# A change to a kernel

A Trainium2 kernel in raw Bass. Each change is traced through the code before it is run; then its result is given, and at the end why.

## The inputs

From the reference program:

~~~python
D_MODEL = 1024
BATCH = 1
SEQ = 256
DEPTH = 1
CHUNK = 64
Q_BLOCK = 128
A_HEADS = 8
A_HEAD_DIM = D_MODEL // 16
A_WIDTH = A_HEADS * A_HEAD_DIM
POOL_WINDOWS = (2, 4, 8, 16)
POOL_GROUPS = len(POOL_WINDOWS)
POOL_WIDTH = D_MODEL // 4
POOL_GROUP_DIM = POOL_WIDTH // POOL_GROUPS
CONV_WIDTH = D_MODEL // 4
CONV_K = 3
N_BRANCH = 3
MIX_WIDTH = A_WIDTH + POOL_WIDTH + CONV_WIDTH
D_FF = 4 * D_MODEL
RMS_EPS = 1e-6
NEG_INF = -1e30
IN_COLS = 3 * A_WIDTH + A_HEADS + POOL_WIDTH + 3 * CONV_WIDTH + N_BRANCH * D_MODEL
MIX_WIDTH_2 = D_MODEL
HEAD_DIM = 64
A_WIDTH_2 = D_MODEL // 4
B_WIDTH = D_MODEL // 2
C_WIDTH = D_MODEL // 4
A_HEADS_2 = A_WIDTH_2 // HEAD_DIM
B_HEADS = B_WIDTH // HEAD_DIM
C_GROUPS = C_WIDTH // HEAD_DIM
IN_COLS_2 = 2 * A_WIDTH_2 + 3 * B_WIDTH + 2 * C_WIDTH
CHUNK_2 = 128
MOBA_BLOCK = 256
MOBA_TOPK = 3
Q_BLK = 64
CONV_WIDTH_2 = 31
MEM_LEN = 256
X_HEADS = 4
X_HEAD_DIM = D_MODEL // X_HEADS
D_FF_2 = 4 * D_MODEL
EPS = 1e-6
def setup_inputs(seed=0):
    out = dict(first_inputs(seed))
    for name, value in second_inputs(seed + 1).items():
        if name != "x":
            out[name + "_2"] = value
    return out
def setup_inputs(seed=0):
    import zlib
    import numpy as np
    out = dict(_drawn_inputs(seed))
    spreads = {}
    factors = {'g_mix_post': 2.904,
     'g_ff_pre': 2.889,
     'g_ff_post': 3.222,
     'b_f': 64.0,
     'pool_scale': 2.904,
     'gate_ln_g_2': 14.076,
     'gate_ln_b_2': 35.165,
     'b_s_2': 25.903,
     'b_dw_2': 3.026,
     'conv_gn_b_2': 20.365,
     'conv_gn_g_2': 4.137,
     'post_ffn_g_2': 2.732}
    for name, (base, spread) in spreads.items():
        noise = np.random.default_rng([zlib.crc32(name.encode()), seed]).standard_normal(out[name].shape)
        drawn = base * np.exp(spread * noise) if base else spread * noise
        out[name] = __import__('jax').numpy.asarray(drawn.astype(out[name].dtype))
    for name, factor in factors.items():
        out[name] = (out[name] * factor).astype(out[name].dtype)
    return out
~~~

## The kernel

This version passes the check below. Parts that the changes do not touch are left out, as marked.

~~~python
from contextlib import ExitStack
import numpy as np
import concourse.bass as bass
import concourse.mybir as mybir
from concourse.alu_op_type import AluOpType as ALU
F32 = mybir.dt.float32
F32R = mybir.dt.float32r
ACT = mybir.ActivationFunctionType
AX = mybir.AxisListType
P = 128
D = 1024
S = 256
NT = S // P
KD = D // P
UK = 2
UN = 512
RING = 4
NEG = -1e30
EPS = 1e-6
NH, DH = 8, 64
XD = 256
WINDOWS = (2, 4, 8, 16)
TAPS3, TAPS31 = 3, 31
FF_STEPS = 8
FF_LEAD, FF_NEXT, FF_BANKS = (0,), (2, 6), (0, 2)
CUTS = ((0, P), (P, P + S))
DMA = 16
MIX_B_BANKS, Q2_BANKS = (0, 2), (2, 4)
FL_LO = 32
BLOCK = 32
FOLD_BANK = 7
GATE_M, GATE_F = range(2)
ROWS = (("b_ada", 2), ("g_mix_post", 0), ("b_ada", 5), ("g_ff_post", 0))
SMALL_LOADS = 5
COLUMNS = (("c", 8), ("mem_g_2", 8), ("g_mix_pre", 8), ("b_ada", 48), ("g_ff_pre", 8), ("pre_mix_g_2", 8),
           ("pre_x_g_2", 8), ("pre_ffn_g_2", 8), ("w_dw_2", 62), ("conv_w", 6), ("pool_scale", 2), ("b_dw_2", 2),
           ("conv_gn_g_2", 2), ("conv_gn_b_2", 2), ("gate_ln_g_2", 2), ("gate_ln_b_2", 2))
COL_AT = dict(zip([n for n, _ in COLUMNS], np.cumsum([0] + [k for _, k in COLUMNS]).tolist()))
N_COLS = sum(k for _, k in COLUMNS)
G_MEM, G_MIX, B_ADA, G_FF, G_MIX2, G_X2, G_FF2 = (COL_AT[n] for n in (
    "mem_g_2", "g_mix_pre", "b_ada", "g_ff_pre", "pre_mix_g_2", "pre_x_g_2", "pre_ffn_g_2"))
W_DW, W_CONV, C_POOL, C_BDW, C_GNG, C_GNB, C_LNG, C_LNB = (COL_AT[n] for n in (
    "w_dw_2", "conv_w", "pool_scale", "b_dw_2", "conv_gn_g_2", "conv_gn_b_2", "gate_ln_g_2", "gate_ln_b_2"))
FIRST, MIX_B, GATES = 0, 16, 20
BRANCH, OUT, MEM_KE, FF1 = 44, 52, 60, 62
MEM_K0, GLU2, Q2, K2, MEM_K1, GELU2, V2, MEM_V0 = 126, 130, 134, 138, 142, 144, 148, 152
OUT2, MEM_V1, XQ, XO, FF2 = 156, 164, 168, 176, 184
UNITS = 248
# ... lines 49 to 55 stand in the diff
XO_AHEAD = 4
# ... lines 57 to 63 stand in the diff
    return a % ADA_RING if a < ADA_LATE else (2, 4, 5)[(a - ADA_LATE) % 3]
def ada_loads(a):
    return sum(1 for b in range(a + 1) if ada_slot(b) == ada_slot(a))
def ada_before(a):
    return max((b for b in range(a) if ada_slot(b) == ada_slot(a)), default=None)
def unit_sources(t):
    def unit(w, r0, c0):
        return w[bass.ds(r0, UK * P), bass.ds(c0, UN)].rearrange("(k p) n -> p k n", p=P)
    def tall(w, c0):
        return [w[bass.ds(j * 2 * UK * P, 2 * UK * P), bass.ds(c0, S)].rearrange("(k p) n -> p k n", p=P) for j in range(2)]
    def slab(w, c0):
        return [unit(w, j * UK * P, c0) for j in range(RING)]
    def feed_forward(w1, w2):
        def back(i):
            return [unit(w2, i * UN + (q % 2) * UK * P, (q // 2) * UN) for q in range(RING)]
        units = slab(w1, 0)
        for i in range(FF_STEPS - 1):
            units += slab(w1, (i + 1) * UN) + back(i)
        return units + back(FF_STEPS - 1)
    units = []
    w_in = t["w_in"][0]
    for k in range(KD):
        rows = w_in[bass.ds(k * P, P), :]
        units += [rows[:, c:c + 2 * w].rearrange("p (a n) -> p a n", n=w)[:, :, 0:UN]
                  for c, w in ((0, UN), (2 * UN, UN + NH))]
    for s in range(1, 8):
        units += slab(w_in, 3 * NH * DH + NH + s * UN)
    for w in (t["w_branch"][0], t["w_out"][0]):
        units += slab(w, 0) + slab(w, UN)
    w_in2, w_xkv = t["w_in_2"][0], t["w_xkv_2"][0]
    units += tall(w_xkv, UN)
    units += feed_forward(t["w_ff1"][0], t["w_ff2"][0])
    units += slab(w_xkv, 0)
    for c0 in (2048, 512, 1024):
        units += slab(w_in2, c0)
    units += tall(w_xkv, UN + S) + slab(w_in2, 0) + slab(w_in2, 1536) + slab(w_xkv, 2 * UN)
    units += [unit(t["w_out_2"][0], k * UK * P, n * UN) for n, k in OUT2_ORDER]
    units += slab(w_xkv, 3 * UN)
    units += slab(t["w_xq_2"][0], 0) + slab(t["w_xq_2"][0], UN)
    units += [unit(t["w_xo_2"][0], k * UK * P, n * UN) for n, k in XO_ORDER]
    units += feed_forward(t["w_ff1_2"][0], t["w_ff2_2"][0])
    assert len(units) == UNITS
    return units
def ada_source(t, a):
    if a < ADA_FIRST:
        return t["w_ada_T"][bass.ds((D if a % 2 == 0 else 0) + a // 2 * P, P), :]
    if ADA_COLS <= a < ADA_LATE:
        return t["w_ada_T"][bass.ds(2 * D + (a - ADA_COLS) * P, P), :]
    k, c = (a - ADA_FIRST) % KD, (2 if a < ADA_COLS else 5) * D
    return t["w_ada"][0][bass.ds(k * P, P), c:c + D]
def gate_bank(c):
    return 2 * ((c + 1) % 2) if c else 6
def as_f32(ap):
    return ap.bitcast(F32)
def two(buf, k):
    return buf[:, k:k + 2, :]
def pair(buf, k):
    return buf[:, k:k + 2].rearrange("p a s -> p (a s)")
class Count:
    def __init__(self, sem, base):
        self.sem, self.base = sem, base
    def at(self, n):
        return self.sem, self.base + n
class Shared:
    def __init__(self, new, names):
        self.sems, self.n = {name: new(name) for name in names}, dict.fromkeys(names, 0)
    def stage(self, name, per):
        base = self.n[name]
        self.n[name] += per
        return Count(self.sems[name], base)
class Turn:
    NAMES = ("norm_squares", "norm_rstd", "normed", "turned", "turned_hi", "turned_lo", "norm_made")
    def __init__(self, shared, scaled_first, halves=(1, 1), made=0, by_tile=False):
        self.halves = halves
        self.squares = shared.stage("norm_squares", NT)
        self.rstd = shared.stage("norm_rstd", NT if scaled_first else 1)
        self.normed = shared.stage("normed", sum(halves) if scaled_first else 0)
        self.turned = shared.stage("turned", 0 if by_tile else KD // 2)
        self.hi = shared.stage("turned_hi", 0 if by_tile else KD)
        self.lo = shared.stage("turned_lo", 0 if by_tile else KD)
# ... lines 144 to 168 left out
class Attention:
    NAMES = ("scores", "logits_read", "logit_max", "exp", "exp_recip", "prob", "prob_turned", "probT",
             "attended", "attended_hi", "attended_br")
    def __init__(self, shared):
        (self.scores, self.logits, self.max, self.exp, self.recip, self.prob, self.turned, self.probT, self.out,
         self.br_hi, self.br) = (shared.stage(name, 4) for name in self.NAMES)
class Signals:
    def __init__(self, new):
# ... lines 177 to 207 left out
        self.att1, self.att2, self.cross = Attention(attentions), Attention(attentions), Attention(attentions)
# ... lines 209 to 242 left out
class Memory:
    def __init__(self, nc, ctx):
# ... lines 245 to 343 left out
        self.turned1 = [probT[:, :, 0:384]] * 4
# ... lines 345 to 378 left out
def sp_program(nc, t, out, m, s):
# ... lines 380 to 386 left out
    def load_ada(a):
        slot = ada_slot(a)
        if ada_before(a) is not None:
# ... lines 390 to 413 left out
def act_program(nc, t, m, s):
# ... lines 415 to 426 left out
    def square_sum(turn, tt, src, junk=m.junk):
# ... lines 428 to 433 left out
    def gain_hi(turn, gain, dst, pairs=range(KD // 2), ps=m.chunk_ps, single=None):
        for b in pairs:
            act.wait_ge(*turn.turned.at(b + 1))
# ... lines 437 to 440 left out
    def shifted_hi(turn, gain, shift):
        for k in range(KD):
            if k % 2 == 0:
                act.wait_ge(*turn.turned.at(k // 2 + 1))
# ... lines 445 to 491 left out
    def take_both(a, g, b, turned):
        act.wait_ge(*a.turned.at(g + 1))
        act.copy(turned, m.banks[:, b:b + 2, 0:384]).then_inc(a.probT.sem, 1)
# ... lines 495 to 513 left out
    def affine_chunk(k):
# ... lines 515 to 518 left out
        else:
            act.wait_ge(*s.xm.turned.at(1))
        affine(s.xm, k, m.h_f32[:, k, :] if k else m.x_ps(0))
    def x_copy(b):
        act.wait_ge(*s.xm.turned.at(b + 1))
# ... lines 524 to 568 left out
    def attention1(step):
        for g, at in enumerate(ATT1_AT):
            if step == at + 1:
                exponentials(s.att1, g, m.soft1[g])
            if step == at + 2:
                normalize(s.att1, g, m.soft1[g])
            if step == at + 4:
                take_both(s.att1, g, 6, m.turned1[g])
            if step == at + 5:
                attended_hi(s.att1, g, 6, g)
    for j in range(RING):
# ... lines 580 to 582 left out
        if j == ADA_UNIT - RING - MIX_B:
            ada_begin()
        attention1(j)
    for c in range(6):
        for j in range(RING):
# ... lines 588 to 595 left out
            if i == ATT1_AT[2] + 4 - RING:
# ... lines 597 to 621 left out
    for j in range(2 * RING):
        after(BRANCH + j)
        if j < NT:
            if j == 0:
                act.wait_ge(s.mem_in, DMA)
                act.wait_ge(*s.att1.scores.at(4))
# ... lines 628 to 658 left out
    def feed_forward(f, post, beside=None):
        def hidden_hi(j, w2_end, tile0):
            if w2_end is not None:
# ... lines 662 to 680 left out
        for q in range(RING):
            if f is s.ff2 and q == 0:
                act.wait_ge(s.tile0_out, 1)
                act.copy(pair(m.hid, 0), bank[0][:, :]).then_inc(s.tile_out, 1)
            if f is s.ff2 and q == 3:
                take_half(u + RING, 1, pair(m.hid, 2), s.tile_out)
            after(u + q)
        if f is s.ff2:
            squares(s.ff2t, s.post_x)
        if f is s.ff1:
# ... lines 691 to 693 left out
        for i in range(FF_STEPS - 1):
            last = i == FF_STEPS - 2
            for q in range(RING):
                after(u + q)
                if f is s.ff2 and i == q == 0:
# ... lines 699 to 709 left out
        if post.order is BY_HALF:
# ... lines 711 to 758 left out
        if step in (1, 2, 8, 9):
            g = (1, 2, 8, 9).index(step)
            exponentials(a, g, m.soft2[g])
        if step in (2, 3):
            normalize(a, step - 2, m.soft2[step - 2])
        if step in (4, 5, 13):
# ... lines 765 to 775 left out
        if step in (13, 15):
# ... lines 777 to 839 left out
    def cross_turned(h):
        act.wait_ge(*s.cross.turned.at(h + 1))
# ... lines 842 to 899 left out
def dve_program(nc, m, s):
# ... lines 901 to 951 left out
    def gain_lo(turn, gain, dst_hi, dst_lo, pairs=range(KD // 2), ps=m.chunk_ps, single=None):
# ... lines 953 to 973 left out
    def add_parts(part, banks, dst, sem):
        for i, b in enumerate(banks):
            dve.wait_ge(part, i + 1)
# ... lines 977 to 995 left out
    def folded_row(b, n, i):
        dve.wait_ge(s.row_folded, i + 1)
        dve.wait_ge(s.rows_in, 2 * DMA)
        part = m.ada_part[:, n, :]
        dve.tensor_tensor(part, bank[b][:, 0:BLOCK], m.row_cols[:, i, 0, :], ALU.add).then_inc(s.gate_row, 1)
        dve.wait_ge(s.gate_row, 3 * i + 1)
        dve.tensor_tensor(part, part, m.row_cols[:, i, 1, :], ALU.mult).then_inc(s.gate_row, 1)
# ... lines 1003 to 1006 left out
    def post_scale(post, n, tt, b, row, factor=None):
        dve.wait_ge(*post.squares.at(post.nth(n, tt)))
        cs = slice(n * UN, n * UN + UN)
        if factor is None:
# ... lines 1011 to 1056 left out
    def mix_columns(k):
        scale = m.adacol[:, KD + k:KD + k + 1]
        dve.wait_ge(s.ada_used, 2 * k + 1)
        dve.tensor_tensor(scale, scale, cols[:, G_MIX + k:G_MIX + k + 1], ALU.mult).then_inc(s.mix_cols, 1)
    def lo_half(u, i):
        dve.wait_ge(s.hi_done if i else s.hi_first, u + 1)
        dve.tensor_tensor(m.lo[:, u, i, :], m.raw[:, u, i, :], as_f32(m.hi[:, u, i, :]),
                          ALU.subtract).then_inc(s.lo_done if i else s.lo_first, 1)
    dve.wait_ge(s.silu_ok, 1)
    for dst in (m.silu_ps, m.silu_row):
        own.then(dve.transpose(dst.rearrange("p (j c) -> p j c", c=BLOCK),
                               m.silu_block[:, :].unsqueeze(2).to_broadcast([P, BLOCK, BLOCK])))
    dve.wait_ge(s.cols_in, DMA)
    b_ada = cols[:, B_ADA:B_ADA + 6 * KD].rearrange("p (a b k) -> p a b k", a=2, k=KD)
    own.then(dve.tensor_scalar(m.scale_1[:, :, :], b_ada[:, :, 1, :], 1.0, None, ALU.add))
    ada()
    mix_columns(0)
    ada()
    lo_half(0, 0)
    shifted_lo(s.xm, 0)
    lo_half(0, 1)
    ada()
    lo_half(1, 0)
    lo_half(1, 1)
    mix_columns(1)
    ada()
    for k in range(1, KD):
        lo(2 * k)
        shifted_lo(s.xm, k)
        if k < KD - 1:
            ada()
        lo(2 * k + 1)
        if k < KD - 1:
            mix_columns(k + 1)
            ada()
    dve.wait_ge(s.silu_ok, 2)
    dve.wait_ge(s.consts_ok, 1)
    dve.wait_ge(s.ident_ok, 1)
    dve.tensor_tensor(m.pick[0:2 * NH, :], m.ident[0:2 * NH, 0:NH], m.ident[0:2 * NH, NH:2 * NH],
                      ALU.add).then_inc(s.pick_ok, 1)
    dve.reciprocal(m.rcount[:, :, 0:16], m.cnt16[:, 0:2, :]).then_inc(s.rcount_ok, 1)
    dve.wait_ge(s.fl_split, 1)
    dve.tensor_tensor(m.fl_parts[:, :, FL_LO:FL_LO + 2 * NH].rearrange("p k (a h) -> p k a h", a=2),
                      m.w_fl[:, :, :].unsqueeze(2).to_broadcast([P, KD, 2, NH]),
                      as_f32(m.fl_parts[:, :, 0:2 * NH]).rearrange("p k (a h) -> p k a h", a=2),
                      ALU.subtract).then_inc(s.fl_split, 1)
    take_half(15, 1, pair(m.qT, 2), s.q_out)
    take_half(15, 3, pair(m.kT, 2), s.k_out)
    dve.wait_ge(s.v_ps, 1)
    dve.tensor_copy(m.v_tok[:, 1, :], bank[5][:, :]).then_inc(s.v_out, 1)
    after(12)
    take_half(16, 7, pair(mix, 2), s.mixA_out)
    after(13)
    rows = slice(0, 2 * NH)
    dve.wait_ge(s.fl_sum, 1)
    dve.scalar_tensor_tensor(out=m.fl_z, in0=bank[4][rows, S:2 * S], scalar=m.bf_col[rows, :], in1=m.fl_part, op0=ALU.add,
                             op1=ALU.add).then_inc(s.fl_sum, 1)
    dve.wait_ge(s.fl_sum, 2)
    dve.tensor_tensor(m.fl_z, m.fl_z, bank[4][rows, 0:S], ALU.add).then_inc(s.fl_sum, 1)
    dve.wait_ge(s.fl_sum, 3)
    dve.scalar_tensor_tensor(out=m.fl_exp, in0=m.fl_z, scalar=-1.0, in1=m.fl_z, op0=ALU.mult,
                             op1=ALU.min).then_inc(s.fl_neg, 1)
    dve.tensor_scalar(m.fl_relu, m.fl_z, -1.0, 0.0, ALU.mult, ALU.max).then_inc(s.fl_neg, 1)
    after(14)
    dve.wait_ge(s.fl_ln, 1)
    dve.wait_ge(s.fl_neg, 2)
    own.then(dve.tensor_tensor_scan(m.cum_plain, m.fl_relu, m.fl_exp, 0.0, ALU.add, ALU.add))
    dve.tensor_scalar(m.cum_rows, m.cum_plain, 8.0, None, ALU.mult).then_inc(s.cum_rows, 1)
    dve.wait_ge(s.cum_rows, 1)
    own.then(dve.tensor_copy(m.key_round[rows, :], m.cum_rows))
    dve.scalar_tensor_tensor(out=m.key_sums[rows, :], in0=as_f32(m.key_round[rows, :]), scalar=m.low_rows[rows, :],
                             in1=m.cum_rows, op0=ALU.mult, op1=ALU.add).then_inc(s.key_sums, 1)
    after(15)
    def attention1(step):
        if step == 1:
            dve.wait_ge(s.cum_ps, 1)
            dve.tensor_scalar(m.cum8[:, :, :].rearrange("p a h -> p (a h)"), bank[6][:, 0:2 * NH], -1.0, None,
                              ALU.mult).then_inc(s.cum_out, 1)
            dve.wait_ge(s.cum_out, 1)
            dve.wait_ge(s.mask_ok, 1)
# ... lines 1137 to 1143 stand in the diff
            if step == at + 5:
                attended_lo(s.att1, g, 6, g)
    for j in range(RING):
        attention1(j)
        if j == RING - 1:
            add_parts(s.mixB_part, MIX_B_BANKS, mix[:, 4:8], s.mixB_out)
        after(MIX_B + j)
    for c in range(6):
        for j in range(RING):
            i = RING * c + j
            attention1(RING + i)
            if i < 22:
                after(GATES + i)
            attended1(RING + i)
            if i >= 22:
                after(GATES + i)
            if i == 9:
                ada_turn(GATE_M)
            if i == 10:
                ada_sum(GATE_M)
            if i == 18:
                folded_row(FOLD_BANK, GATE_M, 0)
            if i == 13:
                dve.wait_ge(s.mixers_hi, 1)
                for tile in range(2):
                    ins = dve.scalar_tensor_tensor(out=m.br_lo[:, 4 + tile, :], in0=bank[7][:, tile * S:tile * S + S],
                                                   scalar=cols[:, C_POOL + tile:C_POOL + tile + 1],
                                                   in1=as_f32(m.br_hi[:, 4 + tile, :]), op0=ALU.mult, op1=ALU.subtract)
                ins.then_inc(s.mixers_br, 1)
                dve.wait_ge(s.mixers_hi, 2)
                dve.tensor_tensor(m.br_lo[:, 6:8, :], m.conv_y1, as_f32(m.br_hi[:, 6:8, :]),
                                  ALU.subtract).then_inc(s.mixers_br, 1)
    def merged_lo(n):
        for i in range(2):
            k = 4 * n + 2 * i
            dve.wait_ge(s.merged_hi, 2 * n + i + 1)
            dve.tensor_tensor(two(m.h_lo, k), m.merged_ps(n, i), as_f32(two(m.h_hi, k)),
                              ALU.subtract).then_inc(s.merged_lo, 1)
    for n in range(2):
        for br, (units, banks) in enumerate(zip(((0, 1), (2,), (3,)), BRANCH_BANKS[n])):
            for j in units:
                u = BRANCH + RING * n + j
                if j == units[-1]:
                    dve.wait_ge(s.used, u + 1)
                    dve.wait_ge(s.gates_out, 12)
                    for i, b in enumerate(banks):
                        g = pair(gates, KD * br + 4 * n + 2 * i)
                        dve.tensor_tensor(g if br else pair(m.h_f32, 4 * n + 2 * i), g, bank[b][:, :],
                                          ALU.mult).then_inc(s.gated, 1)
                    for i in range(2 if br else 0):
                        dve.wait_ge(s.gated, 6 * n + 2 * br + i + 1)
                        if br == 2:
                            dve.wait_ge(s.merged_two, 2 * n + i + 1)
                        acc = pair(m.h_f32, 4 * n + 2 * i)
                        dve.tensor_tensor(acc, acc, pair(gates, KD * br + 4 * n + 2 * i),
                                          ALU.add).then_inc(s.merged_sum if br == 2 else s.merged_two, 1)
                after(u)
                if n and j == 1:
                    merged_lo(0)
    for j in range(RING):
        if j in (2, 3):
            gain_lo(s.mem, cols[:, G_MEM:G_MEM + KD], m.memT_hi, m.memT_lo, range(2 * j - 4, 2 * j - 2))
        if j == RING - 1:
            dve.wait_ge(s.gate_row, 3)
            for tt in range(NT):
                post_scale(s.post1, 0, tt, OUT_BANKS[0][tt], m.rows[:, 0, :])
        if j == 1:
            merged_lo(1)
        if j == 2:
            spread_row(GATE_M, 0)
        after(OUT + j)
        if j == 0:
            ff_scale()
    post_scale(s.post1, 1, 0, OUT_BANKS[1][0], m.rows[:, 0, :])
    post_add(s.post1, 0, D)
    after(OUT + RING)
    after(OUT + RING + 1)
    scale_rows(s.ff1t, 0, m.x)
    post_scale(s.post1, 1, 1, OUT_BANKS[1][1], m.rows[:, 0, :])
    post_add(s.post1, 1, D)
# ... lines 1224 to 1252 left out
    def feed_forward(f, post, row, width, beside=None):
# ... lines 1254 to 1282 left out
        for q in range(RING):
            if f is s.ff2 and q in (0, 3):
                tile_hidden(q // 3)
            after(u + q)
        if f is s.ff1:
# ... lines 1288 to 1290 left out
        for i in range(FF_STEPS - 1):
            last = i == FF_STEPS - 2
            for q in range(RING):
                after(u + q)
                if f is s.ff2 and i == q == 0:
# ... lines 1296 to 1306 left out
        if post.order is BY_HALF:
# ... lines 1308 to 1394 left out
        if step in (0, 1, 6, 7):
            g = (0, 1, 6, 7).index(step)
            take_scores(a, g, pair_bank(g), pair_bank(g) + 1, m.soft2[g], False)
        if step in (2, 3, 9, 10):
# ... lines 1399 to 1406 left out
        if step in (13, 15):
# ... lines 1408 to 1495 left out
        if step in (6, 7):
# ... lines 1497 to 1540 left out
def pool_program(nc, t, m, s):
# ... lines 1542 to 1635 left out
    for tile in range(2):
# ... lines 1637 to 1641 left out
        for step in range(2 * tile + 2):
# ... lines 1643 to 1650 left out
        for rows, buf in ((slice(0, 64), low), (slice(64, P), src)):
# ... lines 1652 to 1654 left out
            if tile == 1 and buf is src:
# ... lines 1656 to 1695 left out
def pe_program(nc, m, s):
# ... lines 1697 to 1765 left out
    def values_mixer(u, k):
        slot, outs = m.slot(u), (bank[4][:, :], bank[5][:, :])
        def part(x, w, start=False, stop=False):
# ... lines 1769 to 1775 left out
        part(m.h_hi, m.hi, start=k == 0)
        part(m.h_lo, m.hi)
        pe.wait_ge(*ready(s.lo_done, s.lo_first, u, 0))
        mm = part(m.h_hi, m.lo, stop=k == KD - 1)
# ... lines 1780 to 1842 left out
    def transposes(turn, src, tt, chunks, ps=m.chunk_ps):
        for k in chunks:
            ins = pe.transpose(ps(k)[:, tt * P:tt * P + P], src[:, tt, k * P:k * P + P], m.ident[:, :])
            if tt == NT - 1 and k % 2:
                ins.then_inc(turn.turned.sem, 1)
    def turn_normed(turn, ahead=None):
# ... lines 1849 to 1866 left out
    def memory_slab(u, n, b0, after=None, beside=None):
# ... lines 1868 to 1879 left out
        for _ in range(n):
            pe.matmul(bank[0][:, 0:P], m.ones[:, :], m.ones[:, :], start=True, stop=True)
    def turn_first():
        free[2] = free[3] = s.ada_used, 2
        pe.wait_ge(s.ident_ok, 1)
        for tt in range(NT):
            for n in range(2):
                pe.wait_ge(*s.xm.scaled(tt, n))
                transposes(s.xm, m.norm, tt, range(4 * n, 4 * n + 4), m.x_ps)
        for i, b in enumerate(X_COPIES):
            free[X_BANKS[b]] = s.x_turned, i + 1
        free[X_BANKS[0]] = s.x_turned, len(X_COPIES) + 1
    pe.wait_ge(s.ones_ok, 1)
    run_up(13)
    turn_first()
    run_up(4)
    def forget_logits():
        claim(4)
        pe.wait_ge(s.fl_split, 2)
        rows = slice(0, FL_LO + 2 * NH)
        for k in range(KD):
            mm = pe.matmul(bank[4][rows, :], m.fl_parts[:, k, :], m.h_both[:, k].rearrange("p a s -> p (a s)"),
                           start=k == 0, stop=k == KD - 1)
        mm.then_inc(s.fl_ps, 1)
        free[4] = s.fl_sum, 3
    def cumulative():
        claim(6)
        pe.wait_ge(s.cum_rows, 1)
        for tt in range(NT):
            ins = pe.transpose(bank[6][:, tt * NH:tt * NH + NH], m.cum_rows[0:NH, tt * P:tt * P + P], m.ident[0:NH, 0:NH])
        ins.then_inc(s.cum_ps, 1)
        free[6] = s.cum_out, 1
    for k in range(KD):
        queries_keys(2 * k, k)
        values_mixer(2 * k + 1, k)
    free[0] = free[1] = s.q_out, 2
    free[2] = free[3] = s.k_out, 2
    free[4] = free[5] = s.v_out, 2
    forget_logits()
    free[6] = free[7] = s.mixA_out, 2
    def scores(a, g, banks, forget=False):
        for e, tt, c0, c1 in parts():
            rows = slice(64 * e, 64 * e + 64)
            mm = pe.matmul(bank[banks[e]][:, c0:c1], m.qT[rows, g, tt * P:tt * P + P], m.kT[rows, g, 0:c1 - c0],
                           start=tt == 0, stop=not forget, skip_group_check=True)
        if not forget:
            scored(a, g, banks, mm)
    def scored(a, g, banks, mm):
        mm.then_inc(a.scores.sem, 1)
        free[banks[0]] = free[banks[1]] = a.logits.at(g + 1)
    def add_sums(a, g, banks, i):
        e, tt, c0, c1 = parts()[i]
        head = 2 * g + e
        mm = pe.matmul(bank[banks[e]][:, c0:c1], m.pick[:, head:head + 1].to_broadcast([P, P]),
                       m.key_sums[:, 0:c1 - c0], start=False, stop=True, skip_group_check=True)
        if i == 3:
            scored(a, g, banks, mm)
    def turn_prob(a, g, banks, soft):
        claim(*banks)
        pe.wait_ge(*a.prob.at(g + 1))
        for e in range(2):
            for c in range(0, 3 * P, P):
                ins = pe.transpose(bank[banks[e]][:, c:c + P], soft[:, e, c:c + P], m.ident[:, :])
        ins.then_inc(a.turned.sem, 1)
        free[banks[0]] = free[banks[1]] = a.probT.at(g + 1)
    def attend(a, g, b, turned):
        claim(b)
        pe.wait_ge(*a.probT.at(g + 1))
        for e in range(2):
            vc = slice((2 * g + e) * DH, (2 * g + e) * DH + DH)
            o = bank[b][64 * e:64 * e + 64]
            pT = turned[:, e, :]
            pe.matmul(o[:, 0:S], m.v_tok[:, 0, vc], pT[:, 0:S], start=True, stop=False, skip_group_check=True)
            mm = pe.matmul(o[:, P:S], m.v_tok[:, 1, vc], pT[:, S:S + P], start=False, stop=True, skip_group_check=True)
        mm.then_inc(a.out.sem, 1)
        free[b] = a.br.at(g + 1)
    def beside1(step):
        here = ATT1_AT.index(step) if step in ATT1_AT else None
        turn = ATT1_AT.index(step - 5) if step - 5 in ATT1_AT else None
        turned = ATT1_AT.index(step - 6) if step - 6 in ATT1_AT else None
# ... lines 1960 to 1966 stand in the diff
            if i == 1 and turn is not None:
                turn_prob(s.att1, turn, (6, 7), m.soft1[turn])
            if here is None:
                return
            if i == 0:
                claim(4, 5)
                if here == 0:
                    pe.wait_ge(s.q_out, 2)
                    pe.wait_ge(s.k_out, 2)
# ... lines 1976 to 1982 stand in the diff
        if i == 0:
            claim(FOLD_BANK)
            pe.wait_ge(s.consts_ok, 1)
            ada_fold(GATE_M, bank[FOLD_BANK][:, 0:BLOCK]).then_inc(s.row_folded, 1)
            free[FOLD_BANK] = s.gate_row, 1
    def attention1(step):
        if step == 2:
            cumulative()
    claim(0, 1, 2, 3)
    for j in range(RING):
        unit_both(MIX_B + j, UK * j, m.h_both, MIX_B_BANKS, j == 0, j == RING - 1).then_inc(s.used, 1)
        attention1(j)
    for i, b in enumerate(MIX_B_BANKS):
        free[b] = free[b + 1] = s.mixB_out, i + 1
    for c in range(6):
        b0 = gate_bank(c)
        claim(b0, b0 + 1)
        for j in range(RING):
            i = RING * c + j
            tokens(GATES + i, UK * j, m.h_hi, m.h_lo, b0, j == 0, j == RING - 1,
                   beside=fold_gate if i == 18 else beside1(RING + i))
            attention1(RING + i)
            if i == 13:
                claim(7)
                pe.wait_ge(s.pooled, 1)
                pe.wait_ge(s.wpool_in, 4 * DMA)
                for tile in range(2):
                    mm = pe.matmul(bank[7][:, tile * S:tile * S + S], m.wpool[:, tile, :], m.pooled[:, tile, :],
                                   start=True, stop=True)
                mm.then_inc(s.mixers_ps, 1)
                free[7] = s.mixers_br, 1
        free[b0], free[b0 + 1] = (s.gates_out, 2 * c + 1), (s.gates_out, 2 * c + 2)
    def turn_merged(n, tt):
        if tt == 0:
            claim(*MERGED_BANKS[n])
        pe.wait_ge(s.merged_sum, 2 * n + tt + 1)
        for c in range(4):
            ins = pe.transpose(m.merged_ps(n, c // 2)[:, c % 2, tt * P:tt * P + P],
                               pair(m.h_f32, 4 * n + 2 * tt)[:, c * P:c * P + P], m.ident[:, :])
            if tt == NT - 1 and c % 2:
                ins.then_inc(s.merged_turned, 1)
        if tt == NT - 1:
            for i, b in enumerate(MERGED_BANKS[n]):
                free[b] = s.merged_lo, 2 * n + i + 1
    for n in range(2):
        for br, (units, banks) in enumerate(zip(((0, 1), (2,), (3,)), BRANCH_BANKS[n])):
            claim(*banks)
            if n == 0 and br == 0:
                pe.wait_ge(*s.att1.br.at(4))
            if n == 0 and br:
                pe.wait_ge(s.mixers_br, br)
            for j in units:
                tokens(BRANCH + RING * n + j, UK * j, m.br_hi, m.br_lo, banks[0], j == units[0], j == units[-1])
                if n and j == 1:
                    turn_merged(0, 0)
                    turn_merged(0, 1)
            for i, b in enumerate(banks):
                free[b] = s.gated, 6 * n + 2 * br + i + 1
    def turn_last(i):
        if i == 1:
            turn_merged(1, 1)
    claim(*OUT_BANKS[0])
    for j in range(RING):
        pe.wait_ge(s.merged_lo, j + 1)
        tokens(OUT + j, UK * j, m.h_hi, m.h_lo, OUT_BANKS[0][0], j == 0, j == RING - 1,
               beside=turn_last if j == 1 else None)
        if j == 0:
            turn_merged(1, 0)
        if j in (1, 2):
            claim(2 * j + 2, 2 * j + 3)
            pe.wait_ge(*s.mem.normed.at(NT))
            for tt in range(NT):
                transposes(s.mem, m.mem, tt, range(4 * j - 4, 4 * j))
            free[2 * j + 2], free[2 * j + 3] = s.mem.lo.at(4 * j - 2), s.mem.lo.at(4 * j)
    claim(*OUT_BANKS[1])
    for tt in range(NT):
        for j in range(RING):
            mm = tile_of(tt, OUT + RING + j, UK * j, m.h_hi, m.h_lo, OUT_BANKS[1][0], j == 0, j == RING - 1)
            if tt == 1:
                mm.then_inc(s.used, 1)
            elif j == RING - 1:
                mm.then_inc(s.post1.ahead.sem, 1)
    for n, tt in BY_HALF:
        free[OUT_BANKS[n][tt]] = s.post1.scaled.at(s.post1.nth(n, tt))
# ... lines 2067 to 2072 left out
    def first_slab_by_tile(u0, turn):
# ... lines 2074 to 2076 left out
        def rounded(tt, chunks, w):
            pe.wait_ge(s.hi_done if w is m.hi else s.lo_done, u0 + chunks[0] // UK + 1)
            for k in chunks:
                pe.wait_ge(s.tile_hi, KD * tt + k + 1)
                mm = product(tt, k, m.h_hi, w, start=k == 0 and w is m.hi)
# ... lines 2082 to 2115 left out
    def feed_forward(f, t, post, beside=None, turn=None):
# ... lines 2117 to 2134 left out
        if f is s.ff2:
# ... lines 2136 to 2142 left out
        for i in range(FF_STEPS - 1):
# ... lines 2144 to 2146 left out
            for q in range(RING):
                unit_both(u + q, UK * q, m.h_both, FF_BANKS if i else FF_NEXT, q == 0, q == RING - 1).then_inc(s.used, 1)
                if f is s.ff2 and i == 0 and q == 1:
# ... lines 2150 to 2153 left out
        if post.order is BY_HALF:
# ... lines 2155 to 2221 left out
    def attend2(g):
        attend(s.att2, g, (7, 6, 4, 6)[g], m.turned2[g])
# ... lines 2224 to 2261 left out
        if step in (0, 1, 6, 7):
# ... lines 2263 to 2267 left out
        if step in (4, 5, 11, 13):
            turn2((4, 5, 11, 13).index(step))
        if step in (13, 15):
# ... lines 2271 to 2332 left out
    def cross_turn(h):
# ... lines 2334 to 2339 left out
        ins.then_inc(s.cross.turned.sem, 1)
# ... lines 2341 to 2404 left out
    feed_forward(s.ff2, s.ff2t, s.post_ff2, turn=turn_tile)
# ... lines 2406 to 2443 left out
~~~

## The check

Each version is built for the chip and then run in the instruction-level simulator with its race detector on. The run must end, and the outputs must be finite and agree with the reference within bounds. A version can fail by a data race, a semaphore race, a deadlock, NaN or inf, wrong values, a read of memory that it has not written, or a refusal by the build. The simulator fills memory that was never written with NaN and refuses most reads of bytes that still belong to an earlier tile.

## Change 1, to the kernel above

~~~diff
--- before.py
+++ after.py
@@ -49,7 +49,7 @@
 BRANCH_BANKS = (((2, 3), (4, 5), (0, 1)), ((6, 7), (2, 3), (4, 5)))
 MERGED_BANKS = ((0, 1), (6, 7))
 OUT_BANKS = ((0, 1), (2, 3))
-ATT1_AT = (5, 10, 15, 21)
+ATT1_AT = (5, 11, 16, 21)
 OUT2_ORDER = [(n, k) for k in (1, 0, 2, 3) for n in (0, 1)]
 OUT2_TILE = {0: 4, 1: 0, 2: 2, 3: 6}
 XO_ORDER = [(n, k) for k in range(4) for n in (0, 1)]
@@ -57,7 +57,7 @@
 X_BANKS = (7, 6, 5, 4)
 X_COPIES = (2, 3, 1)
 ADA_FIRST, ADA_COLS, ADA_LATE, ADA_UNITS, ADA_RING, ADA_UNIT = 16, 24, 40, 48, 6, 20
-ADA_EARLY = [u for u in range(ADA_UNIT, ADA_UNIT + 27) if u - ADA_UNIT not in (6, 11, 25)]
+ADA_EARLY = [u for u in range(ADA_UNIT, ADA_UNIT + 27) if u - ADA_UNIT not in (5, 11, 25)]
 def ada_at(a):
     return ADA_EARLY[a - ADA_FIRST] if a < ADA_LATE else FF1 + 24 + 16 * ((a - ADA_LATE) // 4) + 2 * ((a - ADA_LATE) % 4)
 def ada_slot(a):
@@ -1137,7 +1137,7 @@
         for g, at in enumerate(ATT1_AT):
             if step == at:
                 take_scores(s.att1, g, 4, 5, m.soft1[g], True)
-            if step == at + 2:
+            if step == at + (1 if g in (2,) else 2):
                 reciprocals(s.att1, g)
     def attended1(step):
         for g, at in enumerate(ATT1_AT):
@@ -1960,7 +1960,7 @@
         if here is None and turn is None and turned is None:
             return None
         def beside(i):
-            if turned is not None and i == (1 if turned == 2 else 0):
+            if turned is not None and i == 0:
                 if turned == 0:
                     pe.wait_ge(s.v_out, 2)
                 attend(s.att1, turned, 6, m.turned1[turned])
@@ -1976,7 +1976,7 @@
                     pe.wait_ge(s.key_sums, 1)
                     pe.wait_ge(s.pick_ok, 1)
                 scores(s.att1, here, (4, 5), True)
-            for part in ((0, 1, 2), (3,))[i] if i < 2 else ():
+            for part in ((0, 1, 2, 3), ())[i] if turn is None and i < 2 else ((0, 1, 2), (3,))[i] if i < 2 else ():
                 add_sums(s.att1, here, (4, 5), part)
         return beside
     def fold_gate(i):
~~~

### Trace

1. Hunks in order.
   - `ATT1_AT` goes from (5, 10, 15, 21) to (5, 11, 16, 21). It steers ACT, DVE and PE work on banks 4 to 7, `soft1`, `turned1` and the att1 semaphores.
   - `ADA_EARLY` skips offset 5 instead of 6, which moves one ada unit.
   - DVE `reciprocals` for g = 2 moves to at + 1.
   - PE `attend` always runs at i == 0, where g = 2 used i == 1.
   - `add_sums` issues all four parts at i == 0 when `turn is None`.

2. `ADA_EARLY`: 27 candidates less 3 gives 24, which matches a = 16..39. For a = 16..23 the old offsets were 0,1,2,3,4,5,7,8 and the new ones are 0,1,2,3,4,6,7,8. Only a = 21 moves, from unit 25 to unit 26. The last gate unit is still offset 8, before `if i == 9: ada_turn(GATE_M)`. The loader and the ACT and DVE ada bodies are left out. The printed indices stay ordered.

3. PE timetable, with step = RING + i = 4 + i.
   - g = 0: scores 5, turn 10, attend 11.
   - g = 1: scores 11, turn 16, attend 17.
   - g = 2: scores 16, turn 21, attend 22.
   - g = 3: scores 21, turn 26, attend 27.
   - The last step is 4 + 23 = 27, so the table ends inside the loop.

4. Merged `add_sums`: at steps 5 and 11 `turn` is None (0 and 6 are not in the tuple), so parts 0..3 follow `scores` at i == 0. At 16 and 21 `turn` is 1 and 2, so the split (0,1,2),(3,) remains. Either way `if i == 3: scored(...)` fires once per g, and part 3 follows its own `start=tt == 0` matmuls in PE order. The Trainium skill's PSUM page says matmuls complete in program order, so the accumulation is kept. `key_sums` and `pick_ok` are waited before the g = 0 scores.

5. Early reciprocals: for g = 2, DVE does them at step 17. ACT does `exponentials` at at + 1 = 17, fed by DVE's `take_scores` at 16, and `normalize` at 18. DVE step 17 therefore depends on ACT step 17, which depends on DVE step 16. That makes no cycle in the printed order.

6. Bank 7 at i == 13 (step 17): the pooled matmul does `claim(7)` after turn 1 at step 16, whose `free` is `probT.at(2)`. ACT's `take_both` for g = 1 is at 11 + 4 = 15, ahead of later ACT work, so the claim can be met.

7. Does every step in the table reach `beside1`? The gate loop passes `beside=fold_gate if i == 18 else beside1(RING + i)`. i == 18 is step 22, so `beside1(22)` is never called. Under the old tuple the attends fell on 11, 16, 21 and 27 and the turns on 10, 15, 20 and 26, so step 22 was empty. Now g = 2 has at + 6 = 22. The printed body of `fold_gate` claims `FOLD_BANK`, calls `ada_fold` and sets `free[FOLD_BANK]`; it has no `attend`. The loop's `attention1` on PE only runs `cumulative()` at step 2. So `attend(s.att1, 2, 6, ...)` is never issued.

8. Counting `a.out` (stage of 4): attend 0 gives 1, attend 1 gives 2, attend 2 is missing, and attend 3 at step 27 would give 3. ACT calls `attended_hi(s.att1, g, 6, g)` at at + 5 = 21 for g = 2. Its body is left out. It consumes the output in bank 6 that `out` signals, which by the g + 1 pattern means count 3. Only PE's step 27 can supply that count.

9. Can PE reach step 27? At step 26, `turn_prob` for g = 3 does `pe.wait_ge(*a.prob.at(4))`. ACT makes prob 4 in `normalize` at 21 + 2 = 23, behind the blocked step 21 in ACT's in-order stream. ACT waits for PE's step 27 while PE waits at step 26 for ACT's step 23. That closes a cycle. PE may stall even earlier, on hi halves or `gates_out` that ACT no longer supplies.

10. Should ACT get past that point, the final count still falls short: three attends instead of four would feed `pe.wait_ge(*s.att1.br.at(4))`. If the omitted helpers did not wait on `out`, bank 6 would be read with turned probabilities in it; the `out` semaphore exists for exactly that handoff.

11. Weighing: the other moved pieces close on the printed lines. The collision of g = 2's attend with the fold slot holds on every schedule, and nothing before it is seen to fail. The forecast is a hang in the gate loop, with ACT waiting for the third attended output.

Verdict before the run: it deadlocks (chance of passing: 3 in 100).

### Result

The version deadlocked.

~~~text
DeadlockException: Deadlock detected!
simulate(): machine quiescent with 24 timeline(s) still parked — deadlock:
  core 0 I-215: parked on SemWait { wait: SyncWait { sync_type: semaphore, id: 106, ant_name: Some("lo_done"), wait_mode: sem_ge_imm, wait_value: Some(43), wait_reg: None }, receive_overhead_ns: 0 }
  core 0 I-2329: parked on SemWait { wait: SyncWait { sync_type: semaphore, id: 171, ant_name: Some("attended_hi"), wait_mode: sem_ge_imm, wait_value: Some(3), wait_reg: None }, receive_overhead_ns: 7 }
  core 0 I-3700: parked on SemWait { wait: SyncWait { sync_type: semaphore, id: 145, ant_name: Some("norm_squares"), wait_mode: sem_ge_imm, wait_value: Some(3), wait_reg: None }, receive_overhead_ns: 35 }
  core 0 I-4800: parked on SemWait { wait: SyncWait { sync_type: semaphore, id: 106, ant_name: Some("lo_done"), wait_mode: sem_ge_imm, wait_value: Some(43), wait_reg: None }, receive_overhead_ns: 29 }
[cut]
~~~

## Trying a fix

Step 7 found it: `ATT1_AT[2]` = 16 puts the third attend on step 22, occupied by `fold_gate`. The message's `attended_hi` >= 3 fits DVE's `attended_lo` for g = 2; `lo_done` >= 43 fits unit 42, PE step 26. The rest is cut. A repair must issue both jobs at step 22.

~~~diff
--- before.py
+++ after.py
@@ -1981,4 +1981,5 @@
         return beside
     def fold_gate(i):
+        beside1(RING + 18)(i)
         if i == 0:
             claim(FOLD_BANK)
~~~

Step 22 now runs `attend` for g = 2 in bank 6 and then the fold in bank 7; both claims wait for `probT` count 3, which does not need this attend. All four attends are issued, so `att1.br.at(4)` can be reached. Bank 6 is next claimed at step 26. The risk lies in code after the stall, including the left-out ACT body under `ATT1_AT[2] + 4 - RING`, but the printed counts close. Chance of passing: 85 in 100.

The patched version passed the check.

The run confirms that the attend and the fold can share step 22 and the check found no second fault; the patched version was not run on a chip. The try misplaced one risk: `ATT1_AT[2] + 4 - RING` is i == 16, step 20, so by the printed numbers that ACT body comes before ACT's wait at step 21, not after the stall. It cures the fault and gives up no part of the change. The cause's "must issue both jobs at step 22" is too strong: `fold_gate if i == 18` could name another free step, though that was not tried. That `attended_lo` holds the wait is a guess at a left-out body. No hunk was tested alone.

## Why change 1 failed

The rule is in the code: `tokens` takes one `beside` per unit, and a wait needs its increment. The conditional at i == 18 replaces the callback whole, so it is safe only while the table leaves step 22 empty. The original tuple's spacing gave that protection; no check in the printed lines did. A chip would hang too (not run); the Trainium skill's page on debugging hangs lists unsatisfiable semaphore waits as a cause.

The trace in hindsight. Steps 7 and 8 decided it, and they hold. Step 9 is less exact than the message: it centres on `a.prob.at(4)` at step 26, while PE was held at that same step by a missing low half. Its remark that PE may stall on other missing work allowed for halves, but named the hi ones. Steps 8 and 9 rested on left-out bodies. The pass of the patched version bears out step 11: once the third attend is issued, the other moved pieces close.

To carry over. When a table of step numbers is shifted, list every derived step (here, on PE, at + 5 and at + 6) and check that the dispatching call still reaches it, especially where a conditional replaces the usual callback at one index.
